# A change to a kernel

A Trainium2 kernel in raw Bass. Each change is traced through the code before it is run; then its result is given, and at the end why.

## The inputs

From the reference program:

~~~python
D_MODEL = 1024
BATCH = 1
SEQ = 512
DEPTH = 2
N_META = 16
CHUNK = 128
EPS = 1e-6
SSD_HEADS = 16
SSD_HEAD_DIM = 64
SSD_INNER = SSD_HEADS * SSD_HEAD_DIM
SSD_GROUPS = 4
SSD_STATE = 128
SSD_CONV = 4
SSD_XBC = SSD_INNER + 2 * SSD_GROUPS * SSD_STATE
RET_HEADS = 4
RET_QK_DIM = 256
RET_V_DIM = 256
RET_QK_WIDTH = RET_HEADS * RET_QK_DIM
RET_WIDTH = RET_HEADS * RET_V_DIM
SB_HEADS = 16
SB_HEAD_DIM = 64
SB_WIDTH = SB_HEADS * SB_HEAD_DIM
LRU_WIDTH = 1024
LRU_BLOCKS = 8
LRU_BLOCK = LRU_WIDTH // LRU_BLOCKS
LRU_CONV = 4
LRU_C = 8.0
FFN_DIM = 2816
FFN_CONV = 3
MIX0_IN = SSD_INNER + SSD_XBC + SSD_HEADS + 2 * RET_QK_WIDTH + 2 * RET_WIDTH
MIX0_OUT = SSD_INNER + RET_WIDTH
MIX1_IN = 3 * SB_WIDTH + 2 * LRU_WIDTH
MIX1_OUT = SB_WIDTH + LRU_WIDTH
kernel_name = 'hybrid_ssd_retention_stickbreak_rglru_block'
~~~

The reference program's inputs, by name, type and shape:

~~~text
x: float32 [1, 512, 1024]
meta_tokens: float32 [16, 1024]
l0_mix_norm: float32 [1024]
l0_w_in: float32 [1024, 7184]
l0_ssd_conv_w: float32 [4, 2048]
l0_ssd_conv_b: float32 [2048]
l0_ssd_dt_bias: float32 [16]
l0_ssd_a_log: float32 [16]
l0_ssd_d: float32 [16]
l0_ssd_norm: float32 [1024]
l0_ret_norm: float32 [1024]
l0_w_out: float32 [2048, 1024]
l0_ffn_norm: float32 [1024]
l0_ffn_w_in: float32 [1024, 5632]
l0_ffn_conv_w: float32 [3, 5632]
l0_ffn_conv_b: float32 [5632]
l0_ffn_w_out: float32 [2816, 1024]
l1_mix_norm: float32 [1024]
l1_w_in: float32 [1024, 5120]
l1_lru_conv_w: float32 [4, 1024]
l1_lru_conv_b: float32 [1024]
l1_lru_wa: float32 [8, 128, 128]
l1_lru_ba: float32 [1024]
l1_lru_wx: float32 [8, 128, 128]
l1_lru_bx: float32 [1024]
l1_lru_lambda: float32 [1024]
l1_w_out: float32 [2048, 1024]
l1_ffn_norm: float32 [1024]
l1_ffn_w_in: float32 [1024, 5632]
l1_ffn_conv_w: float32 [3, 5632]
l1_ffn_conv_b: float32 [5632]
l1_ffn_w_out: float32 [2816, 1024]
final_norm: float32 [1024]
~~~

## The kernel

This version passes the check below. Parts that the changes do not touch are left out, as marked.

~~~python
import concourse.bass as bass
from concourse import mybir
from contextlib import ExitStack
P = 128
D_MODEL, SEQ, N_META = 1024, 512, 16
T = SEQ + N_META
H2 = T // 2
KD = D_MODEL // P
EPS = 1e-6
SSD_HEADS, SSD_GROUPS, HEAD = 16, 4, 64
HPG = SSD_HEADS // SSD_GROUPS
RET_HEADS = 4
SB_SCALE = HEAD ** -0.5
LRU_C = 8.0
GELU_C = (2.0 / 3.141592653589793) ** 0.5
FFN = 2816
KF = FFN // P
KH = KF // 2
NT = 5
SZ = [P, P, P, P, T - 4 * P]
WJ = [T - P * j for j in range(NT)]
OFF = [sum(WJ[:j]) for j in range(NT)]
CAUSAL = sum(WJ)
FULL = OFF[4]
PIECES = [(0, 0, 512, 0, 0, 0), (0, 512, 16, 1, 0, 512), (1, 128, 400, 1, 16, 528),
# ... lines 26 to 31 stand in the diff
                  ("ssd_cw", 64), ("ssd_cb", 16), ("ssd_norm", 8), ("ret_norm", 8),
                  ("f0_cw", 3 * 2 * KF), ("f0_cb", 2 * KF), ("f1_cw", 3 * 2 * KF), ("f1_cb", 2 * KF),
                  ("lru_cw", 32), ("lru_cb", 8), ("lru_ba", 8), ("lru_bx", 8), ("lru_lam", 8),
                  ("ssd_d", 16), ("ssd_dtb", 1), ("ssd_alog", 1)]:
    COLS[_name] = _n
# ... lines 37 to 45 left out
class At:
    def __init__(self, a, i, c):
# ... lines 48 to 50 left out
        self.half = (a // 2) * i + c // 2
def wait_count(eng, sem, n):
    if isinstance(n, int) and n <= 0:
        return
    eng.wait_ge(sem, n)
class Chain:
    def __init__(self, eng, sem):
        self.eng, self.sem, self.base, self.n = eng, sem, 0, 0
    def link(self, ins):
        ins.then_inc(self.sem, 1)
        self.n += 1
        self.eng.wait_ge(self.sem, self.base + self.n)
    def enter(self, i, lo, per):
        self.saved, self.per = self.base + self.n, per
        self.base, self.n = self.saved + per * (i - lo), 0
    def leave(self, lo, hi):
        assert self.n == self.per, f"{self.n} links in the loop's body, not {self.per}"
        self.base, self.n = self.saved + self.per * (hi - lo), 0
def build(nc, x_h, vec_h, cst_h, dec_h, w_dt, w_ssd, w_ret, w_out0, w_fi0, w_fo0, w_l1, w_out1, w_fi1, w_fo1,
# ... lines 70 to 73 left out
    with ctx:
        def sb(name, shape, dt=f32, where=ctx):
            return where.enter_context(nc.sbuf_tensor(name, shape, dt))
        def sem(name):
            return ctx.enter_context(nc.semaphore(name))
# ... lines 79 to 81 left out
        raw = [sb(f"raw{s}", [P, KH * P]) for s in range(2)]
        whi = [sb(f"whi{s}", [P, KH * P], f32r) for s in range(2)]
        wlo = [sb(f"wlo{s}", [P, KH * P], f32r) for s in range(2)]
# ... lines 85 to 88 left out
        neg_r = sb("neg_r", [P, 2, P], f32r)
        ident, ones = cst[:, 0:P], cst[:, P:2 * P]
        sq = sb("sq", [P, 2, T])
# ... lines 92 to 95 left out
        def scope():
            return ExitStack()
        with scope() as mix:
            yT = sb("yT", [P, 16, T], f32, mix)
            ub = sb("ub", [P, 2, 3 + T], f32, mix)
            qr, kr = sq, ub[:, :, 3:3 + T]
            vr = sb("vr", [P, 2, T], f32, mix)
            gr = sb("gr", [P, 2, T], f32, mix)
            with scope() as s1:
                xcv = sb("xcv", [P, 4, T], f32, s1)
                zc = sb("zc", [P, 2, T], f32, s1)
                xs_tok = sb("xs_tok", [P, NT, 256], f32, s1)
                x_dt = sb("x_dt", [P, NT, 256], f32, s1)
                z_tok = sb("z_tok", [P, NT, 256], f32, s1)
                y_tok = sb("y_tok", [P, NT, 256], f32, s1)
                cbs = sb("cbs", [P, CAUSAL], f32, s1)
                dec = [sb(f"dec{s}", [P, CAUSAL], f32, s1) for s in range(2)]
                cs_bc = sb("cs_bc", [P, HPG, T], f32, s1)
                dt_tok = sb("dt_tok", [P, NT, SSD_HEADS], f32, s1)
                ncs_tok = sb("ncs_tok", [P, NT, SSD_HEADS], f32, s1)
# ... lines 116 to 118 left out
                ssq_tok = sb("ssq_tok", [P, NT], f32, s1)
                rs_tok = sb("rs_tok", [P, NT], f32, s1)
                neg_half = sb("neg_half", [P, NT], f32, s1)
            with scope() as s2:
# ... lines 123 to 127 left out
                v_tok = sb("v_tok", [P, NT, 256], f32, s2)
                sdec = sb("sdec", [P, CAUSAL], f32, s2)
                o_tok = sb("o_tok", [P, NT, 256], f32, s2)
                stats = sb("stats", [P, NT, 6], f32, s2)
                mv = sb("mv", [P, NT, 2], f32, s2)
                ret_rs = sb("ret_rs", [P, NT], f32, s2)
                ret_nh = sb("ret_nh", [P, NT], f32, s2)
            with scope() as s3:
                qs = [sb(f"qs{s}", [P, T], f32, s3) for s in range(2)]
                ks = [sb(f"ks{s}", [P, T], f32, s3) for s in range(2)]
                vs, gt, xc, tr = vr[:, 0, :], vr[:, 1, :], gr[:, 0, :], gr[:, 1, :]
                ubx = ub[:, 0, :]
                gw = [sb(f"gw{s}", [P, 2 * P], f32, s3) for s in range(2)]
# ... lines 141 to 154 stand in the diff
        with scope() as ffn:
            hid_hi = sb("hid_hi", [P, KF, T], f32r, ffn)
            hid_lo = sb("hid_lo", [P, KF, T], f32r, ffn)
            ubf = [sb(f"ubf{s}", [P, 2 + T], f32, ffn) for s in range(2)]
            cg = sb("cg", [P, T], f32, ffn)
# ... lines 160 to 162 left out
        sp_ = ctx.enter_context(nc.psum_tensor("small", [P, 4, 512], f32))
# ... lines 164 to 170 left out
        raw_in = [sem(f"raw_in{s}") for s in range(2)]
        hi_done, lo_done, unit_done = sem("hi_done"), sem("lo_done"), sem("unit_done")
        pair_free = [sem(f"pair_free{s}") for s in range(2)]
        vec_in, const_in = sem("vec_in"), sem("const_in")
        h_in = [sem(f"h_in{c}") for c in range(KD // 2)]
        sq_done, acc_done, ssq_done, root_done = (sem(n) for n in ("sq_done", "acc_done", "ssq_done", "root_done"))
        rstd_done, nhi_done, nlo_done = sem("rstd_done"), sem("nhi_done"), sem("nlo_done")
        v_seq, a_seq, g_seq = sem("v_seq"), sem("a_seq"), sem("g_seq")
        yhi_done, ylo_done = sem("yhi_done"), sem("ylo_done")
        cg_done, cu_done, sg_done = sem("cg_done"), sem("cu_done"), sem("sg_done")
        hidf_done, hhi_done, hlo_done = sem("hidf_done"), sem("hhi_done"), sem("hlo_done")
        final_done, out_done = sem("final_done"), sem("out_done")
        dtl_done, aexp_done, cs_done, cs_out = (sem(n) for n in ("dtl_done", "aexp_done", "cs_done", "cs_out"))
        dtx_done, dtT_done, dtok_done, bc_in = sem("dtx_done"), sem("dtT_done"), sem("dtok_done"), sem("bc_in")
        conv_done, silu_done, txs_done, xstok_done = (
            sem(n) for n in ("conv_done", "silu_done", "txs_done", "xstok_done"))
        tz_done, ztok_done, cb_done, cbs_done = (sem(n) for n in ("tz_done", "ztok_done", "cb_done", "cbs_done"))
        arg_done, e_done, es_done, m_done, y_done, ytok_done = (
            sem(n) for n in ("arg_done", "e_done", "es_done", "m_done", "y_done", "ytok_done"))
        yz_done, ysq_done, yrs_done, yn_done, tout_done, yout_done = (
            sem(n) for n in ("yz_done", "ysq_done", "yrs_done", "yn_done", "tout_done", "yout_done"))
        tab_in, rot_done, tv_done, vtok_done, sc_done, sdec_done = (
            sem(n) for n in ("tab_in", "rot_done", "tv_done", "vtok_done", "sc_done", "sdec_done"))
        o_done, mv_done, rrs_done, on_done, tro_done, yret_done, gs_done = (
            sem(n) for n in ("o_done", "mv_done", "rrs_done", "on_done", "tro_done", "yret_done", "gs_done"))
        gw_in = [sem(f"gw_in{s}") for s in range(2)]
        xc_done, gates_done, tri_done, la_done, lb_done, root1_done = (
            sem(n) for n in ("xc_done", "gates_done", "tri_done", "la_done", "lb_done", "root1_done"))
        z_done, l_done, spf_done, suf_done, w_done, pv_done, so_done = (
# ... lines 200 to 206 stand in the diff
        def _(sp):
            def unit(w, src, kt=KD):
                wait_count(sp, lo_done, w.v - 1)
                sp.dma_start(raw[w.par][:, 0:kt * P], src).then_inc(raw_in[w.par], 16)
            for c in range(KD // 2):
                sp.dma_start(hT[:, 2 * c:2 * c + 2, :], x_h[:, 2 * c:2 * c + 2, :]).then_inc(h_in[c], 16)
                if c == 0:
                    unit(At(0, 0, 0), w_dt[0])
            unit(At(0, 0, 1), w_ssd[0])
            for c in range(1, 6):
                unit(At(6, 0, W_SSD + c), w_ssd[c])
            with sp.Fori(1, SSD_GROUPS) as g:
                for c in range(6):
                    unit(At(6, g, W_SSD + c), w_ssd[6 * g + c])
            for c in range(8):
                unit(At(8, 0, W_RET + c), w_ret[c])
            with sp.Fori(1, RET_HEADS) as r:
                for c in range(8):
                    unit(At(8, r, W_RET + c), w_ret[8 * r + c])
            def stream(base, n, src, kt=KD):
                with sp.Fori(0, n // 2) as i:
                    for s in range(2):
                        unit(At(2, i, base + s), src[2 * i + s], kt)
            stream(W_OUT0, 16, w_out0)
            stream(W_FI0, 2 * KF, w_fi0)
            stream(W_FO0, 16, w_fo0, KH)
            def l1_pair(i):
                for b in range(2):
                    for c in range(5):
# ... lines 236 to 241 left out
                        unit(At(10, i, W_L1 + 5 * b + c), w_l1[10 * i + 5 * b + c])
# ... lines 243 to 247 left out
            stream(W_FO1, 16, w_fo1, KH)
            for c in range(KD // 2):
                sp.wait_ge(final_done, 2 * c + 2)
                sp.dma_start(out[:, 2 * c:2 * c + 2, :], yT[:, 2 * c:2 * c + 2, N_META:T]).then_inc(out_done, 16)
            sp.wait_ge(out_done, 16 * (KD // 2))
        @block.tensor
        def _(pe):
            def gemm(w, t, rhs_hi, rhs_lo, k0=0, kt=KD, first=True, last=True, ready=None, after=None):
                pe.wait_ge(lo_done, w.v + 1)
                if first:
                    wait_count(pe, pair_free[t.par], t.half)
                for k in range(kt):
                    if ready is not None:
                        pe.wait_ge(ready[0], ready[1] + k0 + k + 1)
                    cols = slice(k * P, (k + 1) * P)
                    for n, (wp, rp) in enumerate(((whi, rhs_hi), (whi, rhs_lo), (wlo, rhs_hi))):
                        for h in range(2):
                            ins = pe.matmul(gp[t.par][:, h, 0:H2], wp[w.par][:, cols],
                                            rp[:, k0 + k, h * H2:(h + 1) * H2],
                                            start=first and k == 0 and n == 0,
# ... lines 268 to 281 left out
            def to_tokens(src, bank0, done):
                for i in range(NT):
# ... lines 284 to 287 left out
            def to_channels(src, done):
                for i in range(NT):
# ... lines 290 to 293 left out
            def causal(keys, queries, done, once=False):
                for j, q0, n, b, c0, _ in PIECES:
                    for d, (kk, qq) in enumerate(zip(keys, queries)):
                        ins = pe.matmul(sp_[0:SZ[j], b, c0:c0 + n], kk[:, P * j:P * j + SZ[j]], qq[:, q0:q0 + n],
                                        start=(d == 0) if not once else c0 == 0, stop=d == len(keys) - 1,
                                        skip_group_check=once)
                if done is not None:
                    ins.then_inc(done, 1)
            def mix_values(wt, val, dst, done):
                for i in range(NT):
                    for j in range(i + 1):
                        at = OFF[j] + P * (i - j)
                        ins = pe.matmul(dst(i), wt[0:SZ[j], at:at + SZ[i]], val(j), start=j == 0, stop=j == i)
# ... lines 307 to 310 left out
            for c in range(6):
                hgemm(At(6, 0, W_SSD + c), At(6, 0, T_SSD + c))
                if c == 2:
                    pe.wait_ge(cs_done, 1)
                    for n, src in enumerate((dtx, csr)):
                        for i in range(NT):
# ... lines 317 to 344 left out
            def ssd_stage(g):
                for c in range(6):
                    later = c == 0 and not (isinstance(g, int) and g < 2)
                    hgemm(At(6, g, W_SSD + c), At(6, g, T_SSD + c), after=ssd_back(g - 2) if later else None)
# ... lines 349 to 383 left out
            def project(wb, tb, rhs_hi, rhs_lo, kt, ready, per=2):
                def tile(i, s, first_pair):
                    for kh in range(per):
                        gemm(At(2 * per, i, wb + per * s + kh), At(2, i, tb + s), rhs_hi, rhs_lo, k0=kh * kt, kt=kt,
                             first=kh == 0, last=kh == per - 1, ready=ready if first_pair and s == 0 else None)
# ... lines 389 to 402 left out
            project(W_FO0, T_FO0, hid_hi, hid_lo, KH, (hlo_done, 0))
            def scores(n, b, e):
                rows = slice(HEAD * e, HEAD * (e + 1))
                causal([ks[b][rows, :]], [qs[b][rows, :]], None, once=True)
                for j, _, _, bk, c0, _ in (PIECES[0], *PIECES[2:]):
                    ins = pe.matmul(sp_[0:SZ[j], bk, c0:c0 + SZ[j]], ident_b[0:SZ[j], 0:SZ[j]],
# ... lines 409 to 428 stand in the diff
                wait_count(pe, so_done, 2 * n + e)
                mix_values(wts[e], lambda j: sv_tok[0:SZ[j], j, HEAD * e:HEAD * (e + 1)],
                           lambda i: sp_[0:SZ[i], 3, HEAD * i:HEAD * (i + 1)], pv_done)
            def heads_out(n):
                pe.wait_ge(so_done, 2 * n + 2)
                for i in range(NT):
# ... lines 435 to 437 left out
            def gates(n, b, half_n):
                pe.wait_ge(xc_done, n + 1)
                pe.wait_ge(gw_in[b], 16 * (half_n + 1))
                for gate, (b0, b1, c1) in enumerate(((0, 1, 0), (2, 1, 16))):
                    pe.matmul(sp_[:, b0, 0:512], gw[b][:, gate * P:(gate + 1) * P], xc[:, 0:512],
                              start=True, stop=True)
                    ins = pe.matmul(sp_[:, b1, c1:c1 + 16], gw[b][:, gate * P:(gate + 1) * P], xc[:, 512:T],
                                    start=True, stop=True)
                ins.then_inc(gates_done, 1)
            def v_out(n):
                wait_count(pe, ysb_done, n)
                for i in range(4):
                    pe.transpose(sp_[:, 3, P * i:P * (i + 1)], vs[:, P * i:P * (i + 1)], ident)
                for e, (bk, c0) in enumerate(V_LAST):
# ... lines 452 to 482 stand in the diff
                hgemm(At(10, 0, W_L1 + c), At(10, 0, T_L1 + c), ready=(nlo_done, 2 * KD) if c == 0 else None,
                      after=norm_behind(2) if c == 0 else None)
            for b in range(2):
                l1_block(0, b)
# ... lines 487 to 500 left out
            project(W_FO1, T_FO1, hid_hi, hid_lo, KH, (hlo_done, KF))
            sum_squares(4)
        @block.scalar
        def _(act):
            ch = Chain(act, a_seq)
            def split_hi(w, kt=KD):
                act.wait_ge(raw_in[w.par], 16 * (w.half + 1))
                wait_count(act, unit_done, w.v - 1)
                act.activation(whi[w.par][:, 0:kt * P], raw[w.par][:, 0:kt * P], ACT.Copy).then_inc(hi_done, 1)
                act.wait_ge(hi_done, w.v + 1)
            def gained(n, m):
                act.activation(hn_hi[:, m, :], hT[:, m, :], ACT.Copy, scale=pcol(NORMS[n], m)).then_inc(nhi_done, 1)
            def square(n, m, s):
                wait_count(act, acc_done, KD * n + m - 1)
                act.activation(sq[:, s, :], hT[:, m, :], ACT.Square).then_inc(sq_done, 1)
            def root(n):
                act.wait_ge(ssq_done, n + 1)
                act.activation(halves(rstd[:]), sp_[:, 0:2, 0:H2], ACT.Sqrt, scale=1.0 / D_MODEL,
                               bias=eps_col[:, 0:1]).then_inc(root_done, 1)
# ... lines 520 to 533 left out
            act.activation(aexp[:], pcol("ssd_alog", rows=16), ACT.Exp).then_inc(aexp_done, 1)
            split_hi(At(6, 0, W_SSD + 2))
            act.wait_ge(dtx_done, 1)
            ch.link(act.activation(dtl, dtx, ACT.Abs))
            ch.link(act.activation(dtl, dtl, ACT.Exp, scale=-1.0))
            act.activation(dtl, dtl, ACT.Ln, bias=1.0).then_inc(dtl_done, 1)
# ... lines 540 to 547 left out
            def ssd_small(g, step):
# ... lines 549 to 551 left out
                if step == 1:
                    act.wait_ge(txs_done, g + 1)
                    wait_count(act, ytok_done, HPG * g)
                    act.activation(xs_tok[:, 0:4, :].rearrange("p (b i) c -> p b (i c)", b=2), sp_[:, 0:2, :], ACT.Copy)
                    act.activation(xs_tok[0:SZ[4], 4, :], sp_[0:SZ[4], 2, 0:256], ACT.Copy).then_inc(xstok_done, 1)
                    for h in range(2):
                        decay(g, h)
                if step == 2:
                    act.wait_ge(tz_done, g + 1)
                    wait_count(act, yz_done, g)
                    act.activation(z_tok[:, 0:4, :].rearrange("p (b i) c -> p b (i c)", b=2), sp_[:, 0:2, :], ACT.Copy)
                    act.activation(z_tok[0:SZ[4], 4, :], sp_[0:SZ[4], 2, 0:256], ACT.Copy).then_inc(ztok_done, 1)
                if step == 3:
                    act.wait_ge(cb_done, g + 1)
                    for b, n, at in BANKS:
                        act.activation(cbs[:, at:at + n], sp_[:, b, 0:n], ACT.Copy)
                    act.activation(cbs[0:SZ[4], FULL:CAUSAL], sp_[0:SZ[4], 2, 416:432], ACT.Copy).then_inc(cbs_done, 1)
# ... lines 569 to 571 left out
                if step == 5:
                    act.wait_ge(yz_done, g + 1)
                    wait_count(act, yrs_done, g)
                    for i in range(NT):
# ... lines 576 to 578 left out
                if step == 6:
                    act.wait_ge(tout_done, g + 1)
                    for c in range(2):
                        act.activation(yT[:, 2 * g + c, 0:512], sp_[:, 2 * c, :], ACT.Copy, scale=pcol("ssd_norm", 2 * g + c))
                        ins = act.activation(yT[:, 2 * g + c, 512:T], sp_[:, 2 * c + 1, 0:16], ACT.Copy,
                                             scale=pcol("ssd_norm", 2 * g + c))
                    ins.then_inc(yout_done, 1)
            def decay(g, h):
# ... lines 587 to 589 left out
                act.activation(e[0:SZ[4], FULL:CAUSAL], e[0:SZ[4], FULL:CAUSAL], ACT.Exp).then_inc(e_done, 1)
# ... lines 591 to 615 left out
            def ret_gate(r, c):
                t = At(8, r, T_RET + 6 + c)
                act.wait_ge(pair_free[t.par], t.half + 1)
                act.activation(gr[:, c, :], gr[:, c, :], ACT.Silu).then_inc(gs_done, 1)
            def ret_small(r, step):
                if step == 1:
                    act.wait_ge(tv_done, r + 1)
                    wait_count(act, o_done, r)
                    act.activation(v_tok[:, 0:4, :].rearrange("p (b i) c -> p b (i c)", b=2), sp_[:, 0:2, :], ACT.Copy)
                    act.activation(v_tok[0:SZ[4], 4, :], sp_[0:SZ[4], 2, 0:256], ACT.Copy).then_inc(vtok_done, 1)
# ... lines 626 to 650 left out
            def y_part(dst, tiles, wb):
                for k, y in enumerate(tiles):
                    act.activation(dst[:, k, :], yT[:, y, :], ACT.Copy).then_inc(yhi_done, 1)
# ... lines 654 to 661 left out
            def project(wb, tb, kt, n, per=2, following=True):
                def tile(i, s, m, last=False):
# ... lines 664 to 670 left out
                    act.wait_ge(pair_free[t.par], t.half + 1)
# ... lines 672 to 681 left out
            def ffn_in(wb, tb, L):
# ... lines 683 to 685 left out
                def hid(i):
                    act.wait_ge(hidf_done, KF * L + i)
                    act.activation(hid_hi[:, i - 1, :], hidf[:], ACT.Copy).then_inc(hhi_done, 1)
# ... lines 689 to 697 left out
                pair(KF - 1, KH)
                split_hi(At(2, KF, wb + 1), KH)
# ... lines 700 to 707 left out
            project(W_FO0, T_FO0, KH, 2)
            split_hi(At(10, 0, W_L1 + 1))
            root(2)
            act.wait_ge(spl_done, 1)
            ch.link(act.activation(nspt[:], pcol("lru_lam", 0, 8), ACT.Abs))
# ... lines 713 to 734 stand in the diff
                act.wait_ge(suf_done, 2 * n + e + 1)
                wait_count(act, pv_done, 2 * n + e - 1)
                for b, w, at in BANKS:
                    act.activation(wts[e][:, at:at + w], sp_[:, b, 0:w], ACT.Exp)
                act.activation(wts[e][0:SZ[4], FULL:CAUSAL], sp_[0:SZ[4], 2, 416:432], ACT.Exp).then_inc(w_done, 1)
            def l1_gates(n):
                act.wait_ge(gates_done, n + 1)
                wait_count(act, ylru_done, n)
                for dst, gate, (b0, b1, c1) in ((tr, 0, (0, 1, 0)), (ti, 1, (2, 1, 16))):
                    act.activation(dst[:, 0:512], sp_[:, b0, 0:512], ACT.Tanh, scale=0.5, bias=hb_col(gate, n))
                    ins = act.activation(dst[:, 512:T], sp_[:, b1, c1:c1 + 16], ACT.Tanh, scale=0.5,
                                         bias=hb_col(gate, n))
# ... lines 747 to 755 stand in the diff
                act.activation(sv_tok[:, 0:4, :], sp_[:, 3, :].rearrange("p (i c) -> p i c", c=P), ACT.Copy)
                act.wait_ge(z_done, 2 * n + 1)
                for e, (bk, c0) in enumerate(V_LAST):
                    ins = act.activation(sv_tok[0:SZ[4], 4, HEAD * e:HEAD * (e + 1)], sp_[0:SZ[4], bk, c0:c0 + HEAD],
                                         ACT.Copy)
                ins.then_inc(svtok_done, 1)
            def l1_heads_out(n, following=True):
                act.wait_ge(tso_done, n + 1)
                act.activation(yT[:, n, 0:512], sp_[:, 3, :], ACT.Copy)
                if following:
                    act.wait_ge(gates_done, n + 2)
                act.activation(yT[:, n, 512:T], sp_[:, 1, 32:48], ACT.Copy).then_inc(ysb_done, 1)
            def hb_col(gate, n):
                return hb[:, gate, bass.ds(n, 1)]
            def nsp_col(n):
                return nsp[:, bass.ds(n, 1)]
            for c in range(1, 5):
                split_hi(At(10, 0, W_L1 + c + 1))
            def l1_block(i, b, early=False):
                n = 2 * i + b
                def split(c):
                    split_hi(At(10, i, W_L1 + 5 * (b + 1) + c))
                before = not (isinstance(n, int) and n == 0)
                if before:
# ... lines 780 to 783 left out
                else:
                    split(1)
                if before:
                    l1_heads_out(n - 1)
# ... lines 788 to 800 stand in the diff
            for b in range(2):
                l1_block(0, b)
            with act.Fori(1, 3) as i:
                ch.enter(i, 1, 8)
# ... lines 805 to 815 left out
            act.wait_ge(ylru_done, 8)
# ... lines 817 to 821 left out
            project(W_FO1, T_FO1, KH, 4, following=False)
            root(4)
        @block.vector
        def _(ve):
            ch = Chain(ve, v_seq)
            def split_lo(w, kt=KD):
                ve.wait_ge(hi_done, w.v + 1)
                n = slice(0, kt * P)
                ve.tensor_tensor(wlo[w.par][:, n], raw[w.par][:, n], whi[w.par][:, n].bitcast(f32),
                                 ALU.subtract).then_inc(lo_done, 1)
                ve.wait_ge(lo_done, w.v + 1)
            def gained(n, m):
                ve.wait_ge(nhi_done, KD * n + m + 1)
                ve.scalar_tensor_tensor(hn_lo[:, m, :], hT[:, m, :], pcol(NORMS[n], m), hn_hi[:, m, :].bitcast(f32),
                                        ALU.mult, ALU.subtract).then_inc(nlo_done, 1)
            def add_squares(n, m, s, first=False):
                ve.wait_ge(sq_done, KD * n + m + 1)
                if first:
                    wait_count(ve, ssq_done, n)
                    ve.tensor_copy(acc[:], sq[:, s, :]).then_inc(acc_done, 1)
                else:
                    ve.wait_ge(acc_done, KD * n + m)
                    ve.tensor_tensor(acc[:], acc[:], sq[:, s, :], ALU.add).then_inc(acc_done, 1)
# ... lines 845 to 848 left out
            def evacuate(w, t, dst, scale=None):
                ve.wait_ge(unit_done, w.v + 1)
                if scale is None:
                    ins = ve.tensor_tensor(dst, gout(t.par), halves(rstd[:]), ALU.mult)
                else:
                    ins = ve.scalar_tensor_tensor(dst, gout(t.par), scale, halves(rstd[:]), ALU.mult, ALU.mult)
                ins.then_inc(pair_free[t.par], 1)
            def conv(dst, src, taps, w0, b0, link, done):
                link(ve.tensor_scalar(dst, src[:, taps - 1:taps - 1 + T], w0(taps - 1), b0, ALU.mult, ALU.add))
                for k in range(taps - 2, -1, -1):
                    ins = ve.scalar_tensor_tensor(dst, src[:, k:k + T], w0(k), dst, ALU.mult, ALU.add)
                    if k:
                        link(ins)
                ins.then_inc(done, 1)
            for s in range(2):
                ve.memset(ub[:, s, 0:3], 0.0)
# ... lines 865 to 868 left out
            for m in range(KD):
# ... lines 870 to 874 left out
                add_squares(0, m, m % 2, first=m == 0)
# ... lines 876 to 879 left out
            ve.tensor_copy(neg_r[:], cst[:, 2 * P:4 * P].rearrange("p (a c) -> p a c", a=2))
# ... lines 881 to 886 left out
            ve.tensor_scalar(dtx, dtx, pcol("ssd_dtb", rows=16), None, ALU.add).then_inc(dtx_done, 1)
            def ssd_tile(g, c):
# ... lines 889 to 894 left out
                evacuate(w, t, halves(ub[:, c % 2, 3:3 + T]))
            def ssd_conv(g, c):
                t = At(6, g, T_SSD + c)
                ve.wait_ge(pair_free[t.par], t.half + 1)
                ct = 2 * g + c if c < 2 else (8 + g if c == 2 else 12 + g)
                wait_count(ve, txs_done if c < 2 else cb_done, g)
                conv(xcv[:, c, :], ub[:, c % 2, :], 4, lambda k: pcol("ssd_cw", 4 * ct + k), pcol("ssd_cb", ct),
# ... lines 902 to 954 left out
            def take(g, h):
# ... lines 956 to 961 left out
                ve.tensor_tensor(y_tok[0:SZ[4], 4, c], sp_[0:SZ[4], h, 256:320], xs_tok[0:SZ[4], 4, c],
                                 ALU.add).then_inc(ytok_done, 1)
            for c in range(5):
# ... lines 965 to 976 left out
                if c == 0:
# ... lines 978 to 981 left out
                    ve.tensor_tensor_scan(csr, one_row, dtl, 0.0, ALU.mult, ALU.add).then_inc(cs_done, 1)
# ... lines 983 to 1030 left out
            def rotate(r, dst, src, last_tile, link):
                t = At(8, r, T_RET + last_tile)
                ve.wait_ge(pair_free[t.par], t.half + 1)
# ... lines 1034 to 1040 left out
                ve.tensor_tensor(dst[:, 1, :], dst[:, 1, :], rt[:], ALU.add).then_inc(rot_done, 1)
# ... lines 1042 to 1075 left out
            def ret_stage(r):
                for c in range(8):
# ... lines 1078 to 1085 left out
                    if c == 2:
                        rotate(r, rq, qr, 1, ch.link)
                    if c == 4:
                        rotate(r, rk, kr, 3, ch.link)
# ... lines 1090 to 1098 left out
            rotate(0, rq, qr, 1, ch.link)
            ret_stage(1)
            with ve.Fori(2, RET_HEADS) as r:
                ch.enter(r, 2, 7)
                ret_stage(r)
            ch.leave(2, RET_HEADS)
            def y_part(dst_hi, dst_lo, tiles, wb, count):
                for k, y in enumerate(tiles):
                    ve.wait_ge(yhi_done, count + k + 1)
                    ve.tensor_tensor(dst_lo[:, k, :], yT[:, y, :], dst_hi[:, k, :].bitcast(f32),
                                     ALU.subtract).then_inc(ylo_done, 1)
                    if k == 3:
                        split_lo(At(0, 0, wb + 1))
            def add_tile(w, t, m):
                ve.wait_ge(unit_done, w.v + 1)
                ve.tensor_tensor(halves(hT[:, m, :]), gout(t.par), halves(hT[:, m, :]), ALU.add)\
# ... lines 1115 to 1123 left out
            def project(wb, tb, kt, n, per=2, following=True):
                def tile(i, s, m, last=False):
# ... lines 1126 to 1132 left out
                    add_squares(n, m, s, first=isinstance(m, int) and m == 0)
# ... lines 1134 to 1142 left out
            def ffn_in(wb, tb, L):
                def f_conv(i, half, dst, done):
                    t = At(2, i, tb + half)
                    wait_count(ve, (cg_done, cu_done)[half], KF * L + i)
                    evacuate(At(2, i, wb + half), t, halves(ubf[half][:, 2:2 + T]))
                    ve.wait_ge(pair_free[t.par], t.half + 1)
                    ct = i + KF * half
                    conv(dst[:], ubf[half], 3, lambda k: pcol(f"f{L}_cw", 3 * ct + k), pcol(f"f{L}_cb", ct),
                         ch.link, done)
# ... lines 1152 to 1156 left out
                def lo(i):
                    ve.wait_ge(hhi_done, KF * L + i)
                    ve.tensor_tensor(hid_lo[:, i - 1, :], hidf[:], hid_hi[:, i - 1, :].bitcast(f32),
                                     ALU.subtract).then_inc(hlo_done, 1)
# ... lines 1161 to 1163 left out
                ch.link(ins)
                split_lo(At(2, 0, wb + 2))
                f_conv(0, 0, cg, cg_done)
                def pair(i, kt=KD):
# ... lines 1168 to 1171 left out
                    lo(i)
                pair(1)
                with ve.Fori(2, KF - 1) as i:
                    ch.enter(i, 2, 4)
                    pair(i)
                ch.leave(2, KF - 1)
                pair(KF - 1, KH)
                split_lo(At(2, KF, wb + 1), KH)
                slot_a(KF)
                lo(KF)
            y_part(y_hi, y_lo, LATE[0], W_OUT0 + KD, KD)
            project(W_OUT0 + KD, T_OUT0 + KD, KD, 1, per=1)
            split_lo(At(2, 0, W_FI0 + 1))
            invert(1)
            ffn_in(W_FI0, T_FI0, 0)
# ... lines 1187 to 1193 stand in the diff
            ve.wait_ge(spl_ln, 1)
            ve.wait_ge(spl_done, 1)
# ... lines 1196 to 1216 stand in the diff
                    wait_count(ve, tso_done, n)
                c = slice(HEAD * e, HEAD * (e + 1))
                ve.tensor_copy(so_tok[:, 0:4, c], sp_[:, 3, 0:256].rearrange("p (i d) -> p i d", d=HEAD))
                ve.tensor_copy(so_tok[0:SZ[4], 4, c], sp_[0:SZ[4], 3, 256:320]).then_inc(so_done, 1)
            def l1_tile(i, b, c):
# ... lines 1222 to 1229 left out
                dst = (qs[b % 2][:], ks[b % 2][:], vs, gt, ubx[:, 3:3 + T])[c]
                evacuate(w, t, halves(dst), SB_SCALE if c == 0 else None)
            def lru_in(i, b):
                n = 2 * i + b
                t = At(10, i, T_L1 + 5 * b + 4)
                ve.wait_ge(pair_free[t.par], t.half + 1)
                wait_count(ve, gates_done, n)
# ... lines 1237 to 1260 stand in the diff
                l1_tile(0, 0, c)
            split_lo(At(10, 0, W_L1 + 5))
            def l1_block(i, b, early=False):
                n = 2 * i + b
                def split(c):
                    split_lo(At(10, i, W_L1 + 5 * (b + 1) + c))
# ... lines 1267 to 1275 left out
                else:
                    lru_in(i, b)
                    split(1)
                if not (isinstance(n, int) and n == 0):
                    take_head(n - 1, 1)
                    lru_out(n - 1)
# ... lines 1282 to 1302 stand in the diff
            l1_block(3, 0)
            l1_block(3, 1, early=True)
            add_tile(At(0, 0, W_OUT1 + 4), At(0, 0, T_OUT1 + 4), 4)
            take_head(7, 1)
# ... lines 1307 to 1317 left out
            project(W_FO1, T_FO1, KH, 4, following=False)
            invert(4)
            for m in range(KD):
                ve.scalar_tensor_tensor(yT[:, m, :], hT[:, m, :], pcol("final", m), rstd[:], ALU.mult,
                                        ALU.mult).then_inc(final_done, 1)
        @block.gpsimd
        def _(po):
# ... lines 1325 to 1328 left out
            def mask(buf, done):
                for j in range(NT):
                    blk = buf[0:SZ[j], OFF[j]:OFF[j] + SZ[j]]
# ... lines 1332 to 1335 left out
            with po.Fori(0, SSD_GROUPS) as g:
                ch.enter(g, 0, 1)
# ... lines 1338 to 1341 left out
                po.tensor_scalar(rs_tok[:, 0:4], ssq_tok[:, 0:4], 1.0 / 256, EPS, ALU.mult, ALU.add)
                ch.link(po.tensor_scalar(rs_tok[0:SZ[4], 4:5], ssq_tok[0:SZ[4], 4:5], 1.0 / 256, EPS, ALU.mult, ALU.add))
# ... lines 1344 to 1348 left out
            with po.Fori(0, RET_HEADS) as r:
                ch.enter(r, 0, 1)
                await_count(mv_done, r + 1, 5)
                po.tensor_scalar(ret_rs[:, 0:4], mv[:, 0:4, 1], 1.0, EPS, ALU.mult, ALU.add)
                ch.link(po.tensor_scalar(ret_rs[0:SZ[4], 4:5], mv[0:SZ[4], 4:5, 1], 1.0, EPS, ALU.mult, ALU.add))
# ... lines 1354 to 1357 left out
def kernel(**inputs):
# ... lines 1359 to 1393 left out
    half = P
    inv = (1.0 / (f(10000.0) ** (np.arange(half, dtype=f) / f(half - 1)))).astype(f)
# ... lines 1396 to 1405 left out
    z0, x0, b0, c0 = 0, 1024, 2048, 2560
    dt0, q0 = 3072, 3088
# ... lines 1408 to 1431 left out
~~~

## The check

Each version is built for the chip and then run in the instruction-level simulator with its race detector on. The run must end, and the outputs must be finite and agree with the reference within bounds. A version can fail by a data race, a semaphore race, a deadlock, NaN or inf, wrong values, a read of memory that it has not written, or a refusal by the build. The simulator fills memory that was never written with NaN and refuses most reads of bytes that still belong to an earlier tile.

## Change 1, to the kernel above

~~~diff
--- before.py
+++ after.py
@@ -26,6 +26,9 @@
           (2, 256, 272, 2, 0, 928), (3, 384, 144, 2, 272, 1200), (4, 512, 16, 2, 416, 1344)]
 BANKS = [(0, 512, 0), (1, 416, 512), (2, 416, 928)]
 V_LAST = ((1, 416), (2, 432))
+LATER1, LATER2, LATER3, LATER = 528, 928, 1200, 1216
+OWN_BANKS = [(2, 0, 432, 928), (1, 0, 416, 512), (0, 0, 512, 0)]
+LATER_BANKS = [(2, P, 288, LATER2), (1, 0, 416, 384), (0, P, 384, 0)]
 COLS = {}
 _n = 0
 for _name, _k in [("mix0", KD), ("ffn0", KD), ("mix1", KD), ("ffn1", KD), ("final", KD),
@@ -141,14 +144,20 @@
                 sv_tok = sb("sv_tok", [P, NT, P], f32, s3)
                 so_tok = sb("so_tok", [P, NT, P], f32, s3)
                 lbuf = sb("lbuf", [P, CAUSAL], f32, s3)
-                spb = sb("spb", [P, CAUSAL], f32, s3)
                 sp_hi = sb("sp_hi", [P, CAUSAL], f32r, s3)
-                sp_lo = sb("sp_lo", [P, CAUSAL], f32r, s3)
+                later_hi = sb("later_hi", [P, LATER], f32r, s3)
                 wts = [sb(f"wts{s}", [P, CAUSAL], f32, s3) for s in range(2)]
-                ti, la, lt, lb, ge = (sb(n, [P, T], f32, s3) for n in ("ti", "la", "lt", "lb", "ge"))
+                lt, lb = (sb(n, [P, T], f32, s3) for n in ("lt", "lb"))
+                ge, ti, la = ub[:, 1, 3:3 + T], sq[:, 0, :], sq[:, 1, :]
                 hb = sb("hb", [P, 2, 8], f32, s3)
                 nsp = sb("nsp", [P, 8], f32, s3)
                 nspt = sb("nspt", [P, 8], f32, s3)
+                with scope() as sums:
+                    spb = sb("spb", [P, CAUSAL], f32, sums)
+                    later = sb("later", [P, LATER], f32, sums)
+                with scope() as rests:
+                    sp_lo = sb("sp_lo", [P, CAUSAL], f32r, rests)
+                    later_lo = sb("later_lo", [P, LATER], f32r, rests)
             with scope() as s4:
                 y_hi = sb("y_hi", [P, KD, T], f32r, s4)
                 y_lo = sb("y_lo", [P, KD, T], f32r, s4)
@@ -200,7 +209,8 @@
             sem(n) for n in ("z_done", "l_done", "spf_done", "suf_done", "w_done", "pv_done", "so_done"))
         tvs_done, svtok_done, tso_done, ysb_done, gu_done, gth_done, ylru_done = (
             sem(n) for n in ("tvs_done", "svtok_done", "tso_done", "ysb_done", "gu_done", "gth_done", "ylru_done"))
-        sum_done, sphi_done = sem("sum_done"), sem("sphi_done")
+        sum_done, sphi_done, later_done, lathi_done, latlo_done = (
+            sem(n) for n in ("sum_done", "sphi_done", "later_done", "lathi_done", "latlo_done"))
         prep_done, spl_done, spl_ln = sem("prep_done"), sem("spl_done"), sem("spl_ln")
         block = ctx.enter_context(nc.Block())
         @block.sync
@@ -409,20 +419,25 @@
                                     never[0:SZ[j], 0:SZ[j]], start=False, stop=True, skip_group_check=True)
                 ins.then_inc(z_done, 1)
             def suffix(n, e):
-                pe.wait_ge(spf_done, 2 * n + e + 1)
+                head = 2 * n + e
                 if e == 0:
                     pe.wait_ge(svtok_done, n + 1)
-                for j, q0, w, bk, c0, _ in PIECES:
-                    for jj in range(j, NT):
-                        lo = max(q0, P * jj)
-                        if lo >= q0 + w:
-                            continue
-                        lhs = neg_r[0:SZ[j], 0, 0:SZ[j]] if jj == j else neg_r[0:SZ[jj], 1, 0:SZ[j]]
-                        at = OFF[jj] + lo - P * jj
-                        for part in (sp_hi, sp_lo):
-                            ins = pe.matmul(sp_[0:SZ[j], bk, c0 + lo - q0:c0 + w], lhs,
-                                            part[0:SZ[jj], at:at + q0 + w - lo], start=False, stop=True,
-                                            skip_group_check=True)
+                for k, (bk, c0, w, at) in enumerate(OWN_BANKS):
+                    pe.wait_ge(sphi_done, 3 * head + k + 1)
+                    pe.matmul(sp_[:, bk, c0:c0 + w], neg_r[:, 0, :], sp_hi[:, at:at + w], start=False, stop=True,
+                              skip_group_check=True)
+                pe.wait_ge(spf_done, head + 1)
+                for bk, c0, w, at in OWN_BANKS:
+                    pe.matmul(sp_[:, bk, c0:c0 + w], neg_r[:, 0, :], sp_lo[:, at:at + w], start=False, stop=True,
+                              skip_group_check=True)
+                pe.wait_ge(lathi_done, head + 1)
+                for bk, c0, w, at in LATER_BANKS:
+                    pe.matmul(sp_[:, bk, c0:c0 + w], neg_r[:, 1, :], later_hi[:, at:at + w], start=False, stop=True,
+                              skip_group_check=True)
+                pe.wait_ge(latlo_done, head + 1)
+                for bk, c0, w, at in LATER_BANKS:
+                    ins = pe.matmul(sp_[:, bk, c0:c0 + w], neg_r[:, 1, :], later_lo[:, at:at + w], start=False,
+                                    stop=True, skip_group_check=True)
                 ins.then_inc(suf_done, 1)
             def values(n, e):
                 pe.wait_ge(w_done, 2 * n + e + 1)
@@ -452,31 +467,31 @@
                     ins = pe.matmul(sp_[0:SZ[4], bk, c0:c0 + HEAD], vs[:, 512:T], ident[:, HEAD * e:HEAD * (e + 1)],
                                     start=True, stop=True)
                 ins.then_inc(tvs_done, 1)
-            def l1_small(i, b, unit, half):
+            def l1_small(i, b, unit, k):
                 n = 2 * i + b
                 before = not (isinstance(n, int) and n == 0)
-                if (unit, half) == (0, 0) and before:
+                if (unit, k) == (0, 3) and before:
                     values(n - 1, 1)
-                if (unit, half) == (0, 1):
+                if (unit, k) == (0, 7):
                     if before:
                         heads_out(n - 1)
                     gates(n, b, i)
-                if (unit, half) == (1, 0):
+                if (unit, k) == (1, 3):
                     pe.wait_ge(tri_done, n + 1)
                     v_out(n)
                     scores(n, b, 0)
-                if (unit, half) == (2, 1):
+                if (unit, k) == (3, 0):
                     suffix(n, 0)
-                if (unit, half) == (3, 0):
+                if (unit, k) == (3, 3):
+                    pe.wait_ge(w_done, 2 * n + 1)
+                    scores(n, b, 1)
                     values(n, 0)
-                    scores(n, b, 1)
-                if (unit, half) == (4, 1):
+                if (unit, k) == (4, 7):
                     suffix(n, 1)
             def l1_block(i, b, ready=None):
                 for c in range(5):
                     def after(k):
-                        if k % 4 == 3:
-                            l1_small(i, b, c, k // 4)
+                        l1_small(i, b, c, k)
                     hgemm(At(10, i, W_L1 + 5 * (b + 1) + c), At(10, i, T_L1 + 5 * (b + 1) + c),
                           ready=ready if c == 0 else None, after=after)
             for c in range(5):
@@ -713,22 +728,25 @@
             ch.link(act.activation(nspt[:], nspt[:], ACT.Exp, scale=-1.0))
             act.activation(nspt[:], nspt[:], ACT.Ln, bias=1.0).then_inc(spl_ln, 1)
             act.wait_ge(spl_done, 2)
-            def soft(n, e):
+            def soft(n, e, split_between):
                 act.wait_ge(z_done, 2 * n + e + 1)
-                for b, w, at in BANKS:
-                    act.activation(lbuf[:, at:at + w], sp_[:, b, 0:w], ACT.Abs)
-                ch.link(act.activation(lbuf[0:SZ[4], FULL:CAUSAL], sp_[0:SZ[4], 2, 416:432], ACT.Abs))
-                act.activation(lbuf[:, 0:FULL], lbuf[:, 0:FULL], ACT.Exp, scale=-1.0)
-                ch.link(act.activation(lbuf[0:SZ[4], FULL:CAUSAL], lbuf[0:SZ[4], FULL:CAUSAL], ACT.Exp, scale=-1.0))
-                for b, w, at in BANKS:
-                    if b == 2:
-                        act.activation(lbuf[0:SZ[4], FULL:CAUSAL], lbuf[0:SZ[4], FULL:CAUSAL], ACT.Ln, bias=1.0)
+                act.activation(lbuf[0:SZ[4], FULL:CAUSAL], sp_[0:SZ[4], 2, 416:432], ACT.Abs)
+                for b, w, at in reversed(BANKS):
+                    ins = act.activation(lbuf[:, at:at + w], sp_[:, b, 0:w], ACT.Abs)
+                ch.link(ins)
+                act.activation(lbuf[0:SZ[4], FULL:CAUSAL], lbuf[0:SZ[4], FULL:CAUSAL], ACT.Exp, scale=-1.0)
+                ch.link(act.activation(lbuf[:, 0:FULL], lbuf[:, 0:FULL], ACT.Exp, scale=-1.0))
+                split_between()
+                act.activation(lbuf[0:SZ[4], FULL:CAUSAL], lbuf[0:SZ[4], FULL:CAUSAL], ACT.Ln, bias=1.0)
+                for b, w, at in reversed(BANKS):
                     act.activation(lbuf[:, at:at + w], lbuf[:, at:at + w], ACT.Ln, bias=1.0).then_inc(l_done, 1)
-                for b, w, at in BANKS:
-                    act.wait_ge(sum_done, 3 * (2 * n + e) + b + 1)
+                for k, (b, w, at) in enumerate(reversed(BANKS)):
+                    act.wait_ge(sum_done, 3 * (2 * n + e) + k + 1)
                     if b == 2:
                         act.activation(sp_hi[0:SZ[4], FULL:CAUSAL], spb[0:SZ[4], FULL:CAUSAL], ACT.Copy)
                     act.activation(sp_hi[:, at:at + w], spb[:, at:at + w], ACT.Copy).then_inc(sphi_done, 1)
+                act.wait_ge(later_done, 2 * n + e + 1)
+                act.activation(later_hi[:], later[:], ACT.Copy).then_inc(lathi_done, 1)
             def load_exp():
                 act.activation(idle_a[:, 0:1], eps_col[:], ACT.Exp)
             def weigh(n, e):
@@ -747,9 +765,9 @@
                 ins.then_inc(tri_done, 1)
                 act.wait_ge(tri_done, n + 1)
                 act.activation(lt[:], tr, ACT.Tanh, scale=nsp_col(n), bias=nsp_col(n))
-                act.activation(la[:], tr, ACT.Exp, scale=nsp_col(n), bias=nsp_col(n)).then_inc(la_done, 1)
+                act.activation(la, tr, ACT.Exp, scale=nsp_col(n), bias=nsp_col(n)).then_inc(la_done, 1)
                 act.wait_ge(gu_done, n + 1)
-                act.activation(ge[:], ge[:], ACT.Tanh, scale=GELU_C).then_inc(gth_done, 1)
+                act.activation(ge, ge, ACT.Tanh, scale=GELU_C).then_inc(gth_done, 1)
             def l1_v(n):
                 act.wait_ge(tvs_done, n + 1)
                 wait_count(act, pv_done, 2 * n)
@@ -788,13 +806,11 @@
                 l1_gates(n)
                 split(2)
                 l1_v(n)
-                soft(n, 0)
-                split(3)
+                soft(n, 0, lambda: split(3))
                 split(4)
                 load_exp()
                 weigh(n, 0)
-                soft(n, 1)
-                split(5)
+                soft(n, 1, lambda: split(5))
                 act.wait_ge(lb_done, n + 1)
                 act.activation(lb[:], lb[:], ACT.Sqrt, scale=0.25).then_inc(root1_done, 1)
                 load_exp()
@@ -1187,7 +1203,11 @@
             project(W_FO0, T_FO0, KH, 2)
             split_lo(At(10, 0, W_L1 + 1))
             invert(2)
-            ch.link(ve.memset(ubx[:, 0:3], 0.0))
+            ve.memset(ubx[:, 0:3], 0.0)
+            for gap in (slice(WJ[1], LATER1), slice(LATER1 + WJ[2], LATER2), slice(LATER2 + WJ[3], LATER3)):
+                ve.memset(later[:, gap], 0.0)
+            ve.memset(spb[:, FULL:CAUSAL], 0.0)
+            ch.link(ve.memset(sp_hi[:, FULL:CAUSAL].bitcast(f32), 0.0))
             ve.tensor_scalar(hb[:, 0, :], pcol("lru_ba", 0, 8), 0.5, None, ALU.mult)
             ve.tensor_scalar(hb[:, 1, :], pcol("lru_bx", 0, 8), 0.5, None, ALU.mult)
             ve.tensor_scalar(nsp[:], pcol("lru_lam", 0, 8), -1.0, 0.0, ALU.mult, ALU.max).then_inc(spl_done, 1)
@@ -1196,21 +1216,36 @@
             ch.link(ve.tensor_tensor(nsp[:], nsp[:], nspt[:], ALU.add))
             ve.tensor_scalar(nsp[:], nsp[:], -0.5 * LRU_C, None, ALU.mult).then_inc(spl_done, 1)
             def soft(n, e):
-                for b, w, at in BANKS:
-                    ve.wait_ge(l_done, 3 * (2 * n + e) + b + 1)
-                    if b == 2:
-                        ve.scalar_tensor_tensor(spb[0:SZ[4], FULL:CAUSAL], sp_[0:SZ[4], 2, 416:432], 0.0,
-                                                lbuf[0:SZ[4], FULL:CAUSAL], ALU.max, ALU.add)
+                first = 3 * (2 * n + e)
+                def add(k):
+                    b, w, at = BANKS[2 - k]
                     ve.scalar_tensor_tensor(spb[:, at:at + w], sp_[:, b, 0:w], 0.0, lbuf[:, at:at + w], ALU.max,
                                             ALU.add).then_inc(sum_done, 1)
-                for b, w, at in BANKS:
-                    ve.wait_ge(sphi_done, 3 * (2 * n + e) + b + 1)
-                    if b == 2:
-                        ve.tensor_tensor(sp_lo[0:SZ[4], FULL:CAUSAL], spb[0:SZ[4], FULL:CAUSAL],
-                                         sp_hi[0:SZ[4], FULL:CAUSAL].bitcast(f32), ALU.subtract)
+                ve.wait_ge(l_done, first + 1)
+                ve.scalar_tensor_tensor(spb[0:SZ[4], FULL:CAUSAL], sp_[0:SZ[4], 2, 416:432], 0.0,
+                                        lbuf[0:SZ[4], FULL:CAUSAL], ALU.max, ALU.add)
+                add(0)
+                ve.wait_ge(sum_done, first + 1)
+                ch.link(ve.tensor_copy(later[:, LATER3:LATER], spb[:, FULL:CAUSAL]))
+                ch.link(ve.tensor_tensor(later[:, LATER2:LATER2 + WJ[3]], spb[:, OFF[3]:OFF[3] + WJ[3]],
+                                         later[:, LATER3 - P:LATER], ALU.add))
+                ch.link(ve.tensor_tensor(later[:, LATER1:LATER1 + WJ[2]], spb[:, OFF[2]:OFF[2] + WJ[2]],
+                                         later[:, LATER2 - P:LATER2 + WJ[3]], ALU.add))
+                ve.wait_ge(l_done, first + 2)
+                add(1)
+                ve.wait_ge(sum_done, first + 2)
+                ve.tensor_tensor(later[:, 0:WJ[1]], spb[:, OFF[1]:OFF[1] + WJ[1]],
+                                 later[:, LATER1 - P:LATER1 + WJ[2]], ALU.add).then_inc(later_done, 1)
+                ve.wait_ge(l_done, first + 3)
+                add(2)
+                ve.wait_ge(later_done, 2 * n + e + 1)
+                for k, (_, _, w, at) in enumerate(OWN_BANKS):
+                    ve.wait_ge(sphi_done, first + k + 1)
                     ins = ve.tensor_tensor(sp_lo[:, at:at + w], spb[:, at:at + w], sp_hi[:, at:at + w].bitcast(f32),
                                            ALU.subtract)
                 ins.then_inc(spf_done, 1)
+                ve.wait_ge(lathi_done, 2 * n + e + 1)
+                ve.tensor_tensor(later_lo[:], later[:], later_hi[:].bitcast(f32), ALU.subtract).then_inc(latlo_done, 1)
             def take_head(n, e):
                 ve.wait_ge(pv_done, 2 * n + e + 1)
                 if e == 0:
@@ -1237,24 +1272,24 @@
                 conv(xc, ubx, 4, lambda k: pcol("lru_cw", 4 * n + k), pcol("lru_cb", n), ch.link, xc_done)
             def gelu_in(n):
                 wait_count(ve, ylru_done, n)
-                ch.link(ve.tensor_tensor(ge[:], gt, gt, ALU.mult))
-                ch.link(ve.tensor_scalar(ge[:], ge[:], 0.044715, 1.0, ALU.mult, ALU.add))
-                ve.tensor_tensor(ge[:], ge[:], gt, ALU.mult).then_inc(gu_done, 1)
+                ch.link(ve.tensor_tensor(ge, gt, gt, ALU.mult))
+                ch.link(ve.tensor_scalar(ge, ge, 0.044715, 1.0, ALU.mult, ALU.add))
+                ve.tensor_tensor(ge, ge, gt, ALU.mult).then_inc(gu_done, 1)
             def lru_var(n):
                 ve.wait_ge(la_done, n + 1)
-                ve.scalar_tensor_tensor(ti[:], ti[:], 1.0, xc, ALU.add, ALU.mult)
+                ve.scalar_tensor_tensor(ti, ti, 1.0, xc, ALU.add, ALU.mult)
                 ch.link(ve.tensor_scalar(lb[:], lt[:], -1.0, 1.0, ALU.mult, ALU.add))
                 ch.link(ve.reciprocal(lb[:], lb[:]))
                 ch.link(ve.scalar_tensor_tensor(lb[:], lt[:], -2.0, lb[:], ALU.mult, ALU.mult))
                 ve.tensor_scalar(lb[:], lb[:], 0.0, None, ALU.max).then_inc(lb_done, 1)
             def gelu_out(n):
                 ve.wait_ge(gth_done, n + 1)
-                ch.link(ve.scalar_tensor_tensor(ge[:], ge[:], 1.0, gt, ALU.add, ALU.mult))
+                ch.link(ve.scalar_tensor_tensor(ge, ge, 1.0, gt, ALU.add, ALU.mult))
             def lru_out(n):
                 ve.wait_ge(root1_done, n + 1)
-                ch.link(ve.tensor_tensor(lb[:], lb[:], ti[:], ALU.mult))
-                ch.link(ve.tensor_tensor_scan(tr, la[:], lb[:], 0.0, ALU.mult, ALU.add))
-                ve.scalar_tensor_tensor(yT[:, 8 + n, :], ge[:], 0.5, tr, ALU.mult, ALU.mult).then_inc(ylru_done, 1)
+                ch.link(ve.tensor_tensor(lb[:], lb[:], ti, ALU.mult))
+                ch.link(ve.tensor_tensor_scan(tr, la, lb[:], 0.0, ALU.mult, ALU.add))
+                ve.scalar_tensor_tensor(yT[:, 8 + n, :], ge, 0.5, tr, ALU.mult, ALU.mult).then_inc(ylru_done, 1)
             for c in range(4):
                 if c > 0:
                     split_lo(At(10, 0, W_L1 + c + 1))
@@ -1282,21 +1317,21 @@
                 gelu_in(n)
                 split(2)
                 tile(0)
-                soft(n, 0)
                 split(3)
                 tile(1)
+                soft(n, 0)
+                split(4)
                 lru_var(n)
-                split(4)
                 tile(2)
                 gelu_out(n)
                 take_head(n, 0)
+                split(5)
                 tile(3)
                 soft(n, 1)
-                split(5)
             for b in range(2):
                 l1_block(0, b)
             with ve.Fori(1, 3) as i:
-                ch.enter(i, 1, 22)
+                ch.enter(i, 1, 34)
                 for b in range(2):
                     l1_block(i, b)
             ch.leave(1, 3)
~~~

### Trace

1. Hunks in order.
 - Constants LATER1 to LATER, OWN_BANKS, LATER_BANKS.
 - Buffers: `later_hi` added; `ti`, `la` become halves of `sq`; `ge` becomes `ub[:, 1, 3:3+T]`; `spb`/`later` and `sp_lo`/`later_lo` sit in two successive scopes.
 - Semaphores `later_done`, `lathi_done`, `latlo_done`.
 - PE `suffix` rewritten on banks 0 to 2; `l1_small` takes k, with new places.
 - ACT `soft` reversed, taking `split_between`; `.` forms of `la` and `ge`; block order.
 - DVE memsets, `soft`, block order, 22 links become 34.

2. Numbers. WJ = 528, 400, 272, 144, 16; OFF = 0, 528, 928, 1200, 1344; CAUSAL = 1360. `later` holds 0:400, 528:800, 928:1072 and 1200:1216, with gaps 400:528, 800:928 and 1072:1200. The three memset slices are exactly those gaps.

3. Do the sums line up? `later[1200:1216]` copies spb block 4. `later[928:1072]` = spb[1200:1344] + later[1072:1216], 144 columns each, 128 of them zero. `later[528:800]` = spb[928:1200] + later[800:1072], 272 each. `later[0:400]` = spb[528:928] + later[400:800], 400 each. Each is the sum over later key blocks, queries aligned.

4. Do the matmul columns line up? Bank 2 from 128, 288 wide, from 928: block 2 at q ≥ 384 takes 144, block 3's own 128 take the zero gap, its last 16 take 1200:1216. Bank 1, 416 wide, from 384: 16 columns for block 0 at q ≥ 512 (384:400), 128 zeros, then 272 from 528. Bank 0 from 128 takes 0:384. OWN_BANKS copies the layout of PIECES, bank 2 being 432 wide to include block 4. All widths are at most 512.

5. Block 4 now contracts 128 rows. Who writes rows 16 to 127? `sp_hi[:, FULL:CAUSAL]` is memset to 0 and ACT rewrites rows 0:16 only. spb's are memset too; `sp_lo` there is 0 − 0. Output rows 16 to 127 at bank 2, 416:432, are extra. V_LAST uses 416:480 of bank 1 and 432:496 of bank 2, and every printed read of the scores at 416:432 takes `0:SZ[4]`, so nothing meets them. The gates matmul filled all of bank 2 earlier, so a stale add there is finite.

6. Does the aliasing hurt? `sums` closes before `rests`, so `sp_lo` lies on spb and `later_lo` on later, same shapes and offsets. `sp_lo = spb - sp_hi` is elementwise in place, with no two-port mode for two tensors. ACT's reads of spb precede via `ve.wait_ge(sphi_done, first + k + 1)`, and k = 0 covers FULL. DVE's own reads of spb for `later` precede by `later_done`. `later_lo` waits `lathi_done`. The zeros survive: 0 − 0 = 0. The second head reads those zeros under the names spb and later though last written as sp_lo and later_lo; these are raw allocations and the bytes are written. A name-based refusal would be builder behaviour not shown.

7. Next head's write over sp_lo while PE reads it? DVE waits `l_done`, which follows `z_done` of the next scores, issued on PE after `suffix`. The Trainium skill's page on TensorE says matmuls complete in program order. Closed. `lbuf` reuse follows `sum_done`; `sp_hi` and `later_hi` reuse follows `suf_done` in weigh, hence `spf_done` and `latlo_done`.

8. PSUM banks. PE writes bank 2 after sphi 1, which follows sum 1, hence DVE's and ACT's reads of bank 2. DVE may still read bank 1 or 0 then, a different bank. Banks 1 and 0 repeat this with sum 2 and 3. V_LAST reads are covered by `svtok_done`. scores(n, b, 1) now precedes values(n, 0); its new `pe.wait_ge(w_done, 2 * n + 1)` holds it behind weigh's reads.

9. Same-engine reads on DVE. Copy waits sum first+1; three links serialise; the final add waits sum first+2. Links: 3 new per soft, two softs, two blocks = 12, and 22 + 12 = 34. ACT keeps two links per soft, 8 per trip.

10. Deadlock? Block n. PE unit 1 k3 gives z; units 1 and 2 need splits 1 and 2 and tile(0). ACT does Abs, Exp, split(3), needing unit 1 done: free. DVE split(3), tile(1), soft. PE unit 3 starts with split 3 and tile 1, then suffix at k0 gets `svtok_done` from ACT's `l1_v` and everything else from the two softs. ACT split(4) needs unit 2, done. Weigh gives w; PE unit 3 k3 runs scores 1 and values 0. DVE has split(4), lru_var, tile(2), take_head 0, then split(5), whose hi comes after z of head 1 and unit 3. Unit 4 has split 4 and tile 2; suffix 1 at k7 is fed by tile(3), soft 1. ACT's `lb_done` was met. No cycle. The last block depends on left-out lines; `l1_block(..., ready)` with index +40 fits it, and a direct call of `l1_small` cannot be seen.

11. `sq` as ti and la: the first write follows gates_done, hence xc_done, hence DVE past its norm 2 squares. Later writes wait `ylru_done` n. Before norm 3 stands `act.wait_ge(ylru_done, 8)`; add_tile for tile 4 takes no squares. `ge` on ub half 1 leaves ubx in half 0. Lines 805 to 815 are unseen.

12. Memsets over FFN memory: they follow invert(2), after every W_FO0 unit was evacuated, so PE has read hid. Space: spb + sp_hi + sp_lo was 16320 bytes, now 20608; minus 6336 for ti, la, ge, a net shrink.

13. Operand rule: the `sp_hi` memset writes through `.bitcast(f32)` into a tensor PE reads as f32r. Zero is exact; whether the build objects to an unrounded writer, the Trainium skill does not say.

14. Weighing: indices, zeros, links, banks and orders hold. The riskiest access is the in-place sp_lo over spb, closed by the `sphi_done` waits and by z_done behind suffix. Residual doubt lies in the f32 memset of an f32r buffer and unseen lines. The forecast is a pass.

Verdict before the run: it passes the check (chance of passing: 80 in 100).

### Result

The version read memory that it had not written, or went out of bounds.

~~~text
RuntimeError: Attempt to read data for sbuf tensor spb (id: 77) accessed memory that's potentially conflicting with
  - sp_lo (line 79, 
~~~

## Trying a fix

The message refuses a read of `spb` (id 77) at bytes that conflict with `sp_lo`; the rest is cut. Step 6 saw this order but dismissed it. `spb[:, FULL:CAUSAL]` is zeroed once. Each head then writes all 128 rows of `sp_lo[:, 928:1360]` over it, while the next head's `scalar_tensor_tensor` renews only rows 0:16. The copy into `later[:, LATER3:LATER]` reads rows 16:128, which still belong to `sp_lo`. The change's `sums` and `rests` scopes set this off. The same slip hits `later`: its gaps 400:528, 800:928 and 1072:1200 pass to `later_lo`. A repair must write these zeros under `spb` and `later` in every head. Doing so in DVE's `soft` keeps the overlay, whereas separate buffers would add 10304 bytes per partition.

~~~diff
--- before.py
+++ after.py
@@ -1205,7 +1205,4 @@
             invert(2)
             ve.memset(ubx[:, 0:3], 0.0)
-            for gap in (slice(WJ[1], LATER1), slice(LATER1 + WJ[2], LATER2), slice(LATER2 + WJ[3], LATER3)):
-                ve.memset(later[:, gap], 0.0)
-            ve.memset(spb[:, FULL:CAUSAL], 0.0)
             ch.link(ve.memset(sp_hi[:, FULL:CAUSAL].bitcast(f32), 0.0))
             ve.tensor_scalar(hb[:, 0, :], pcol("lru_ba", 0, 8), 0.5, None, ALU.mult)
@@ -1223,4 +1220,7 @@
                                             ALU.add).then_inc(sum_done, 1)
                 ve.wait_ge(l_done, first + 1)
+                for gap in (slice(WJ[1], LATER1), slice(LATER1 + WJ[2], LATER2), slice(LATER2 + WJ[3], LATER3)):
+                    ve.memset(later[:, gap], 0.0)
+                ch.link(ve.memset(spb[:, FULL:CAUSAL], 0.0))
                 ve.scalar_tensor_tensor(spb[0:SZ[4], FULL:CAUSAL], sp_[0:SZ[4], 2, 416:432], 0.0,
                                         lbuf[0:SZ[4], FULL:CAUSAL], ALU.max, ALU.add)
@@ -1332,5 +1332,5 @@
                 l1_block(0, b)
             with ve.Fori(1, 3) as i:
-                ch.enter(i, 1, 34)
+                ch.enter(i, 1, 38)
                 for b in range(2):
                     l1_block(i, b)
~~~

Every byte read as `spb` or `later` is now written under that name in the same head. The memsets follow `l_done`, which ACT raises after the previous `weigh` waited for `suf_done`, so PE has finished with both rests. The link orders the zeros before rows 0:16. Four calls of `soft` per trip add four links, 34 to 38, and no space. A coarser ownership rule for the in-place subtraction, or a fault in left-out lines, remains possible. Chance of passing: 77 in 100.

The patched version passed the check.

The pass confirms that zeros written anew under `spb` and `later` remove the refusal, and that 38 links match the body. It does not test the `spb` and `later` hunks apart, and the patched version was not run on a chip. The patch only quiets the check: by the code the bytes held zeros before it, and the program computes the same values after it. It gives up zeroing once. Separate storage for `sp_lo` and `later_lo`, if it fits, would be another repair, so the word "must" in the try holds at most while the overlay is kept. That `weigh` precedes the next block's `soft` rests on left-out lines.

## Why change 1 failed

The check's own text gives the rule: most reads of bytes that still belong to an earlier tile are refused. Here `sp_lo` last wrote the bytes, and the read under the name `spb` was refused although, by the code, their value was right. Waits order accesses but return no bytes. Before the change `spb` and `sp_lo` had their own storage, and the short block was read on rows `0:SZ[4]` only, so no constant had to outlive a head.

By the code, the bytes read would be 0 − 0 = 0 and the waits order the accesses, so only the checker objects (chip not run).

The trace in hindsight. Step 6 found the exact place, "The second head reads those zeros under the names spb and later though last written as sp_lo and later_lo", and then dismissed it: "A name-based refusal would be builder behaviour not shown". Raw allocations were assumed exempt, without support, although the check's text states the refusal. Comparing each write under a name with each read under it, head by head, would have decided the case.

Step 14 then called the overlay closed by the `sphi_done` waits. Those give order only. Its residual doubt about the f32 memset of `sp_hi` was misplaced: the patched version keeps that memset and passes. The recounts hold: 34 links before the patch, 20608 bytes against 16320, less 6336, a net shrink of 2048.

To carry over. When two scoped raw tensors are laid over each other, check that every element written under the second name is written again under the first name before it is next read under the first. In a repeated body, a constant set once before the loop does not survive, for this checker, on the bytes that the other tensor writes.
